# A change to a kernel

A Trainium2 kernel in raw Bass. Each change is traced through the code before it is run; then its result is given, and at the end why.

## The inputs

From the reference program:

~~~python
D_MODEL = 2048
BATCH = 1
SEQ = 256
DEPTH = 2
GRID_W = 64
CTX_LEN = 256
N_EVEN = (DEPTH + 1) // 2
N_ODD = DEPTH // 2
POOL_WINDOWS = (2, 4, 8, 16)
N_POOL = 4
POOL_W = D_MODEL // 2
POOL_GROUP = POOL_W // N_POOL
RWKV_W = D_MODEL // 2
RWKV_HEAD = 64
RWKV_HEADS = RWKV_W // RWKV_HEAD
LORA_W = 64
GN_EPS = 64e-5
ATT_HEADS = 16
HEAD_DIM = D_MODEL // ATT_HEADS
KV_HEADS = 4
GROUP = ATT_HEADS // KV_HEADS
ATT_W = ATT_HEADS * HEAD_DIM
KV_W = KV_HEADS * HEAD_DIM
AXIS_DIM = HEAD_DIM // 2
ROPE_THETA = 10000.0
Q_BLOCK = 128
EV_GATE_W = POOL_W + RWKV_W
EV_IN = POOL_W + 3 * RWKV_W + 4 * LORA_W + EV_GATE_W
EV_SPLITS = (POOL_W, POOL_W + RWKV_W, POOL_W + 2 * RWKV_W, POOL_W + 3 * RWKV_W,
             POOL_W + 3 * RWKV_W + 2 * LORA_W, POOL_W + 3 * RWKV_W + 4 * LORA_W)
OD_IN = ATT_W + 2 * KV_W + ATT_W
DEEPNORM_ALPHA = (2 * DEPTH) ** 0.25
DEEPNORM_BETA = (8 * DEPTH) ** -0.25
DEPTH_2 = 1
N_MEM = 256
D_MIX = D_MODEL
GROUP_W = D_MIX // 4
GLA_HEADS = 4
def setup_inputs(seed=0):
    out = dict(first_inputs(seed))
    for name, value in second_inputs(seed + 1).items():
        if name != "x":
            out[name + "_2"] = value
    return out
def setup_inputs(seed=0):
    import zlib
    import numpy as np
    out = dict(_drawn_inputs(seed))
    spreads = {}
    factors = {'c_ctx': 2.729,
     'mod_b': 8.0,
     'pool_scale': 8.0,
     'rw_mu_lora': 4.712,
     'rw_w2': 8.0,
     'rw_a0': 8.0,
     'rw_k_k': 8.0,
     'rw_k_a': 7.379,
     'rw_gn_g': 8.0,
     'rw_gn_b': 8.0,
     'q_norm_g': 8.0,
     'k_norm_g': 8.0,
     'gla_gk_b_2': 5.535,
     'gla_norm_g_2': 8.0,
     'hy_ffn_b1_2': 8.0,
     'hy_ffn_b2_2': 7.44,
     'hy_sin_freq_2': 8.0,
     'grp_norm_g_2': 4.238,
     'mem_norm_g_2': 8.0,
     'final_norm_g_2': 2.741}
    for name, (base, spread) in spreads.items():
        noise = np.random.default_rng([zlib.crc32(name.encode()), seed]).standard_normal(out[name].shape)
        drawn = base * np.exp(spread * noise) if base else spread * noise
        out[name] = __import__('jax').numpy.asarray(drawn.astype(out[name].dtype))
    for name, factor in factors.items():
        out[name] = (out[name] * factor).astype(out[name].dtype)
    return out
~~~

## The kernel

This version passes the check below. Parts that the changes do not touch are left out, as marked.

~~~python
from contextlib import ExitStack
import numpy as np
import concourse.bass as bass
from concourse import mybir
F32 = mybir.dt.float32
ALU = mybir.AluOpType
ACT = mybir.ActivationFunctionType
AXX = mybir.AxisListType.X
P = 128
D = 2048
KT = D // P
T = 256
SEQ2 = 2 * T
HPS = 8
NBANK = 8
RING = 3
PIECE = 2048
ALPHA = 4.0 ** 0.25
C1 = -0.5 * float(np.exp(-0.5))
GN_EPS = 64e-5
RMS_EPS = 1e-6
DFF = 5632
FT = DFF // P
TWO_PI = 2.0 * float(np.pi)
EV_R, EV_K, EV_V, EV_WD, EV_AD, EV_G = 1024, 2048, 3072, 4096, 4224, 4352
POOL_WINDOWS = (2, 4, 8, 16)
OD_K, OD_V, OD_G = 2048, 2560, 3072
W2_K, W2_V, W2_G, W2_LR, W2_F, W2_H, W2_S = 256, 512, 1024, 1536, 1568, 2080, 3616
def _pack(parts):
    at, cols, off = {}, [], 0
    for name, a in parts:
        a = np.asarray(a, np.float64)
        full = np.zeros((P, a.shape[1]))
        full[: a.shape[0]] = a
        at[name] = (off, a.shape[1])
        cols.append(full)
        off += a.shape[1]
    return np.concatenate(cols, 1).astype(np.float32), at
def constants_main():
    i = np.arange(P)
    same = (i[:, None] // 64) == (i[None, :] // 64)
# ... lines 42 to 58 left out
def constants_pool():
    t = np.arange(T)
    rows = []
    for w in POOL_WINDOWS:
        lo, hi = np.clip(t - w // 2, 0, T), np.clip(t - w // 2 + w, 0, T)
        rows.append(np.tile(1.0 / (hi - lo), (P, 1)))
    return _pack([(f"cnt{g}", r) for g, r in enumerate(rows)])
def constants_rope():
    inv = 10000.0 ** (-np.arange(0, 64, 2, dtype=np.float32) / np.float32(64))
    t = np.arange(T)
    ang = np.stack([(t // 64)[:, None] * inv, (t % 64)[:, None] * inv], 1).reshape(T, 64)
    cos = np.cos(ang).reshape(2, P, 64).transpose(1, 0, 2).reshape(P, 128)
    sin = np.sin(ang).reshape(2, P, 64).transpose(1, 0, 2).reshape(P, 128)
    return _pack([("cos", cos), ("sin", sin)])
def _rows(m):
    k = m.shape[0] // P
    return m.reshape(k, P, -1).transpose(1, 0, 2).reshape(P, -1)
# ... lines 76 to 112 left out
VECS = [
# ... lines 114 to 120 left out
VEC_AT = {}
# ... lines 122 to 128 left out
NVEC = _o
def lay_vectors(x):
    cols = [np.asarray(x[key], np.float32).reshape(-1, P).T for _, key, _ in VECS]
    cols.append(np.asarray(x["rw_mu_lora"], np.float32).reshape(2, 2, 64).transpose(0, 2, 1).reshape(P, 2))
    ffn = np.stack([np.asarray(x[k], np.float32).reshape(64)
                    for k in ("hy_sin_freq_2", "hy_ffn_b1_2", "hy_ffn_b2_2")], 1)
    cols.append(np.concatenate([ffn, ffn], 0))
    return np.ascontiguousarray(np.concatenate(cols, 1))
def lay_transposed(a, b):
    m = np.concatenate([np.asarray(a, np.float32)[0], np.asarray(b, np.float32)[0]], 0) if b is not None \
        else np.asarray(a, np.float32)[0]
    return np.ascontiguousarray(m.T.reshape(KT, P, m.shape[0]).transpose(1, 0, 2))
class Engine:
    def __init__(self, sem):
        self.sem, self.queue, self.count, self.seen = sem, [], 0, {}
    def wait(self, *tokens):
        for t in tokens:
            if t is None:
                continue
            if isinstance(t, list):
                self.wait(*t)
            elif self.seen.get(t[0].name, 0) < t[1]:
                self.seen[t[0].name] = t[1]
                self.queue.append(lambda e, t=t: e.wait_ge(t[0], t[1]))
    def do(self, make, *waits):
        self.wait(*waits)
        self.count += 1
        self.queue.append(lambda e: make(e).then_inc(self.sem, 1))
        return self.sem, self.count
    def quiet(self, make, *waits):
        self.wait(*waits)
        self.queue.append(make)
    def now(self):
        return (self.sem, self.count) if self.count else None
    def play(self, e):
        for f in self.queue:
            f(e)
class Bank:
    def __init__(self, ap):
        self.ap, self.free = ap, []
class Turn:
    def __init__(self, items):
        self.items, self.n = items, 0
    def next(self):
        self.n += 1
        return self.items[(self.n - 1) % len(self.items)]
class Space:
    def __init__(self, ap, base, end):
        self.ap, self.at, self.end = ap, base, end
    def take(self, n):
        a, self.at = self.at, self.at + n
        assert self.at <= self.end, (self.at, self.end)
        return self.ap[:, a:a + n]
def drain(gen):
    for _ in gen:
        pass
def program(nc, I, out, marks=None):
    ctx = ExitStack()
    with ctx:
        def sem(name):
            return ctx.enter_context(nc.semaphore(name))
        def sb(name, n):
            return ctx.enter_context(nc.sbuf_tensor(name, [P, n], F32))
        V, A, G, PE, S = (Engine(sem(f"s_{n}")) for n in ("dve", "act", "pool", "pe", "sp"))
        banks = [Bank(ctx.enter_context(nc.psum_tensor(f"bank{i}", [P, 512], F32))) for i in range(NBANK)]
        n_load = [0]
        def load(dst, src, *waits):
            n_load[0] += 1
            s = sem(f"s_ld{n_load[0]}")
            S.quiet(lambda e: e.dma_start(dst, src).then_inc(s, 16), *waits)
            return s, 16
        def mark(name, ap):
            if marks is not None:
                shp = list(ap.shape)
                o = nc.dram_tensor("dbg_" + name, shp, F32, kind="ExternalOutput").ap()
                sm = sem("s_dbg" + name)
                t = everyone()
                S.quiet(lambda e: e.dma_start(o, ap).then_inc(sm, 16), t)
                S.wait((sm, 16))
                for e in (V, A, G, PE):
                    e.wait((sm, 16))
                marks.append("dbg_" + name)
        def tt(E, o, a, b, op, *w):
            return E.do(lambda e: e.tensor_tensor(o, a, b, op), *w)
        def ts(E, o, a, s1, s2, op0, op1, *w):
            if op1 is None:
                return E.do(lambda e: e.tensor_scalar(o, a, s1, None, op0), *w)
            return E.do(lambda e: e.tensor_scalar(o, a, s1, s2, op0, op1), *w)
        def stt(o, a, s, b, op0, op1, *w):
            return V.do(lambda e: e.scalar_tensor_tensor(o, a, s, b, op0, op1), *w)
        def act(o, a, f, *w, scale=1.0, bias=0.0, accum=None):
            if accum is not None:
                return A.do(lambda e: e.activation(o, a, f, bias=bias, scale=scale, accum_out=accum), *w)
            return A.do(lambda e: e.activation(o, a, f, bias=bias, scale=scale), *w)
        def cp(E, o, a, *w):
            if E is A:
                return act(o, a, ACT.Copy, *w)
            return E.do(lambda e: e.tensor_copy(o, a), *w)
        def mm(o, l, r, start, stop, *w, last=False):
            f = lambda e: e.matmul(o, l, r, start=start, stop=stop)
            return PE.do(f, *w) if last else PE.quiet(f, *w)
        def tr(o, a, *w, last=False):
            f = lambda e: e.transpose(o, a, ident)
            return PE.do(f, *w) if last else PE.quiet(f, *w)
        MUL, ADD, SUB, POW = ALU.mult, ALU.add, ALU.subtract, ALU.pow
        cm_np, cm_at = constants_main()
        cp_np, cp_at = constants_pool()
        cr_np, cr_at = constants_rope()
        cx_np, cx_at = constants_mix()
        cm = sb("cm", cm_np.shape[1])
        vec = sb("vec", NVEC)
        vx = sb("vx", 16)
        smod = sb("smod", KT * 32)
        mrows = sb("mrows", 512)
        modv = sb("modv", 192)
        small = sb("small", 64)
        ring = sb("ring", RING * PIECE)
        free_words = 53140 - (cm_np.shape[1] + NVEC + 16 + KT * 32 + 512 + 192 + 64 + RING * PIECE)
        arena = sb("arena", free_words)
        def C(name, rows=P):
            a, n = cm_at[name]
            return cm[0:rows, a:a + n]
        def vcol(name, i):
            return vec[:, VEC_AT[name][0] + i:VEC_AT[name][0] + i + 1]
        ident = C("ident")
        nh = C("neghalf")
        def everyone():
            return [e.now() for e in (V, A, G, PE)]
        def all_wait(tokens):
            for e in (V, A, G, PE, ):
                e.wait(tokens)
        t_cm = load(cm[:], I["k_main"])
        t_vec = load(vec[:], I["k_vec"])
        slots = [{"sem": sem(f"s_w{i}"), "n": 0, "free": None} for i in range(RING)]
        slot_turn = Turn(list(range(RING)))
        def piece(src, n):
            i = slot_turn.next()
            s = slots[i]
            dst = ring[:, i * PIECE:i * PIECE + n]
            s["n"] += 16
            shaped = dst.rearrange("p (k n) -> p k n", k=src.shape[1])
            S.quiet(lambda e: e.dma_start(shaped, src).then_inc(s["sem"], 16), s["free"])
            return shaped, (s["sem"], s["n"]), s
        def w_src(w, k0, nk, c0, n):
            return w.rearrange("(k p) n -> p k n", p=P)[:, k0:k0 + nk, c0:c0 + n]
        def rows_out(act_t, kt, tiles, w, c0, n, turn, evac, act_tok):
            bs = [turn.next() for _ in tiles]
            nk = min(4, PIECE // n)
            k = 0
            while k < kt:
                m = min(nk, kt - k)
                ap, tok, s = piece(w_src(w, k, m, c0, n), m * n)
                for j in range(m):
                    for b, tl in zip(bs, tiles):
                        end = k + j == kt - 1
                        w8 = [tok, act_tok] + (b.free if k + j == 0 else [])
                        t = mm(b.ap[:, 0:n], act_t(k + j, tl), ap[:, j, :], k + j == 0, end, *w8,
                               last=end or (j == m - 1 and tl == tiles[-1]))
                        if end:
                            evac(b, tl, t)
                s["free"] = PE.now()
                k += m
                yield
        def feats_out(act_t, kt, ntok, w, c0, nf, turn, evac, act_tok):
            bs = [turn.next() for _ in range(nf)]
            n = nf * P
            nk = min(kt, PIECE // n)
            k = 0
            while k < kt:
                m = min(nk, kt - k)
                ap, tok, s = piece(w_src(w, k, m, c0, n), m * n)
                for j in range(m):
                    for f, b in enumerate(bs):
                        end = k + j == kt - 1
                        w8 = [tok, act_tok] + (b.free if k + j == 0 else [])
                        t = mm(b.ap[:, 0:ntok], ap[:, j, f * P:(f + 1) * P], act_t(k + j), k + j == 0, end, *w8,
                               last=end or (j == m - 1 and f == nf - 1))
                        if end:
                            evac(b, f, t)
                    if nf == 1 and j % 2 == 1:
                        if j == m - 1:
                            s["free"] = PE.now()
                        yield
                s["free"] = PE.now()
                k += m
                yield
        def rsqrt_col(o, a, mul, add, *w):
            t = ts(V, o, a, mul, add, MUL, ADD, *w)
            return tt(G, o, o, nh.to_broadcast(list(o.shape)), POW, t, t_cm)
        smv = smod[:].rearrange("p (k s) -> p k s", s=32)
        t_sz = V.do(lambda e: e.memset(smod[:], 0.0))
        cv = [vec[:, VEC_AT[n][0]:VEC_AT[n][0] + 16] for n in ("c", "c_ctx")]
        for i in range(2):
            t = act(vx[:, 0:16], cv[i], ACT.Tanh, t_vec, V.now(), scale=0.5)
            t = ts(V, vx[:, 0:16], vx[:, 0:16], 0.5, 0.5, MUL, ADD, t)
            t_sc = tt(V, smv[:, :, i], vx[:, 0:16], cv[i], MUL, t, t_sz)
        def modulation(l, turn):
            mv = modv[:, 96 * l:96 * l + 96].rearrange("p (f s) -> p f s", s=2)
            mb = vec[:, VEC_AT["mod_b"][0] + 48 * l:VEC_AT["mod_b"][0] + 48 * l + 48]
            for g in range(12):
                b = turn.next()
                for q in range(4):
                    ap, tok, s = piece(w_src(I["mod_w"][l], 4 * q, 4, g * 512, 512), 2048)
                    for j in range(4):
                        t = mm(b.ap[32 * j:32 * j + 32, :], smv[:, 4 * q + j, :], ap[:, j, :], q == 0, q == 3,
                               tok, t_sc, *(b.free if q == 0 else []), last=j == 3)
                    s["free"] = PE.now()
                    yield
                t = cp(A, mrows[:], b.ap[:], t, PE.now())
                b.free = [t]
                yield
                b = turn.next()
                for f in range(4):
                    t1 = mm(b.ap[:, 2 * f:2 * f + 2], mrows[:, f * P:f * P + P], C("pick"), True, True, t, t_cm, b.free,
                            last=f == 3)
                t1 = tt(V, mv[:, 4 * g:4 * g + 4, :], b.ap[:, 0:8].rearrange("p (f s) -> p f s", s=2),
                        mb[:, 4 * g:4 * g + 4].unsqueeze(2).to_broadcast([P, 4, 2]), ADD, t1)
                b.free = [t1]
            mod_tok[l] = ts(V, mv[:, 16:32, :], mv[:, 16:32, :], 1.0, None, ADD, None, t1)
        mod_tok = [None, None]
        def modcol(l, part, ft, side):
            i = 96 * l + (part * 16 + ft) * 2 + side
            return modv[:, i:i + 1]
        SHIFT, SCALE, GATE = 0, 1, 2
        CTX, LAT = 1, 0
        def side_of(seg):
            return CTX if seg == 0 else LAT
        turn_all = Turn(banks)
        sp = Space(arena, 0, free_words)
        hT = sp.take(KT * SEQ2).rearrange("p (k t) -> p k t", k=KT)
        mix_r = sp.take(8 * SEQ2).rearrange("p (k t) -> p k t", k=8)
        mark_mix = sp.at
        t_x = load(hT, I["k_xT"])
        w0h = small[:, 0:16]
        a0h = small[:, 16:32]
        omka = small[:, 32:40]
        v0 = lambda n, w: vec[:, VEC_AT[n][0]:VEC_AT[n][0] + w]
        t_d = ts(V, w0h, v0("w0", 16), 0.5, None, MUL, None, t_vec)
        t_d = ts(V, a0h, v0("a0", 16), 0.5, None, MUL, None, t_vec)
        t_der = ts(V, omka, v0("k_a", 8), -1.0, 1.0, MUL, ADD, t_vec)
        drain(modulation(0, turn_all))
        for ft in range(KT):
            for seg in range(2):
                E = (V, A)[(ft + seg) % 2]
                h = hT[:, ft, seg * T:(seg + 1) * T]
                sd = side_of(seg)
                if E is A:
                    act(h, h, ACT.Identity, t_x, mod_tok[0], scale=modcol(0, SCALE, ft, sd),
# ... lines 377 to 381 left out
        mark('h0', hT)
        big_turn = Turn(banks[0:1])
        side_turn = Turn(banks[1:2])
        unit_turns = [Turn(banks[2:5]), Turn(banks[5:8])]
        lora = [sp.take(256).rearrange("p (j n) -> p j n", j=2) for _ in range(2)]
        lora_sem = [sem(f"s_lora{i}") for i in range(2)]
        lora_tok = [None, None]
        lraw = sp.take(2 * 516)
# ... lines 390 to 392 left out
        def zero(ap, E=G):
            t_z.append(E.do(lambda e: e.memset(ap, 0.0)))
        def padded(ap):
            v = ap.rearrange("p (s t) -> p s t", s=2)
            zero(v[:, :, 0:1])
            zero(v[:, :, 257:258])
            return v
        wd_p, ad_p = padded(lraw[:, 0:516]), padded(lraw[:, 516:1032])
        def to_padded(dst):
            def evac(b, f, t):
                b.free = [act(dst[:, :, 1:257], b.ap[:, 0:512].rearrange("p (s t) -> p s t", s=2), ACT.Copy, t, t_z)]
            return evac
        hk = lambda k: hT[:, k, :]
        drain(feats_out(hk, KT, SEQ2, ev, EV_WD, 1, big_turn, to_padded(wd_p), t_h0))
        drain(feats_out(hk, KT, SEQ2, ev, EV_AD, 1, big_turn, to_padded(ad_p), t_h0))
        t_l = A.now()
        for j, (src, dst) in enumerate(((wd_p, tw), (ad_p, ta))):
            dv = dst.rearrange("p (s t) -> p s t", s=2)
            for d in range(2):
                r = slice(64 * d, 64 * d + 64)
                u = src[r, :, 1:257]
                nb = src[r, :, 0:256] if d == 0 else src[r, :, 2:258]
                t = tt(V, dv[r], nb, u, SUB, t_l, t_z)
                m0 = VEC_AT["mu_lora"][0] + j
# ... lines 417 to 425 left out
        mixr_tok = []
        def big(hp):
            par = hp % 2
            for j, nm in enumerate(("rw_w2", "rw_a2")):
                S.quiet(lambda e, j=j, nm=nm: e.dma_start(lora[par][:, j, :], I[nm][:, hp * P:hp * P + P])
                        .then_inc(lora_sem[par], 16), rkv_free[par])
            lora_tok[par] = (lora_sem[par], 32 * (hp // 2 + 1))
            for i, c0 in enumerate((EV_R, EV_K, EV_V)):
                dst = rkv[par][i]
                def evac(b, f, t, dst=dst):
                    b.free = [act(dst[:, :, 1:257], b.ap[:, 0:512].rearrange("p (s t) -> p s t", s=2),
                                  ACT.Copy, t, t_z, rkv_free[par])]
                yield from feats_out(hk, KT, SEQ2, ev, c0 + P * hp, 1, big_turn, evac, t_h0)
            rkv_tok[par] = A.now()
            def evac_g(b, f, t):
                t1 = act(sg[par], b.ap[:, 0:512], ACT.Tanh, t, V.now(), scale=0.5)
                sg_tok[par] = stt(sg[par], sg[par], 1.0, b.ap[:, 0:512], ADD, MUL, t1)
                b.free = [sg_tok[par]]
            yield from feats_out(hk, KT, SEQ2, ev, EV_G + 1024 + P * hp, 1, big_turn, evac_g, t_h0)
        class Slot:
            def __init__(self):
# ... lines 447 to 480 left out
        def c4(ap):
            return ap.rearrange("p (c t) -> p c t", c=4)
        def c2(ap):
            return ap.rearrange("p (c t) -> p c t", c=2)
        def head_rsqrt(s, b, sq, sums, eps, tok):
            q = b.ap[:, 508:512]
            for c in range(2):
                t = mm(q[:, 2 * c:2 * c + 2], sq[:, c * P:c * P + P], sums[:, 0:P:64], True, True, tok, t_cm, b.free,
                       last=c == 1)
            yield
# ... lines 491 to 498 left out
        def unit(d, hp, seg):
            s, turn, par = slot[d], unit_turns[d], hp % 2
            for E in (V, A, G, PE):
                E.wait(s.fence)
            src = rkv[par]
            t_in = rkv_tok[par]
            mus = [vcol("mu", (d * 3 + i) * 8 + hp) for i in range(3)]
            w_i = d * 8 + hp
            E3v = [s.E[:, 256 * i:256 * i + 256] for i in range(3)]
            tok = {}
            for i, nm in enumerate("rkv"):
                u = src[i][:, seg, 1:257]
                nb = src[i][:, seg, 0:256] if d == 0 else src[i][:, seg, 2:258]
                tg = tt(G, E3v[i], nb, u, SUB, t_in, t_z)
                tok[nm] = stt((s.r, s.k, s.v)[i], E3v[i], mus[i], u, MUL, ADD, tg, t_vec)
            b = turn.next()
            r64 = slice(64 * d, 64 * d + 64)
# ... lines 516 to 540 left out
            yield
            t = ts(V, s.kk, s.k, vcol("k_k", hp), None, MUL, None, tok["k"], t_vec)
            t_sq = tt(G, s.sq, s.kk, s.kk, MUL, t)
            b = turn.next()
# ... lines 545 to 547 left out
            t_bb = tt(V, s.bb, s.kk, s.ag, MUL, t_kk, t_ag)
            t = ts(V, s.t1, s.ag, vcol("k_a", hp), omka[:, hp:hp + 1], MUL, ADD, t_ag, t_der)
            t_kp = tt(V, s.kp, s.k, s.t1, MUL, t, tok["k"])
            t_A = stt(s.AR[:, :, 0, :], c2(s.kk), -1.0, c2(E3v[1]), MUL, MUL, t_kk, t_e)
            t_R = tt(G, s.AR[:, :, 1, :], c2(s.r), c2(E3v[0]), MUL, t_e, tok["r"])
            t_E2D = tt(G, c4(s.E2D), c4(E3v[2]), s.dc[:, 0:4].unsqueeze(2).to_broadcast([P, 4, 64]), MUL, t_e2, t_dc)
            for h in range(2):
# ... lines 555 to 562 left out
            SI = cm[:, cm_at[f"s{d}"][0]:cm_at[f"s{d}"][0] + 256]
# ... lines 564 to 594 left out
            for c in range(2):
                t = tr(b.ap[:, 256 + c * P:256 + c * P + P], s.v[:, c * P:c * P + P], tok["v"], last=c == 1)
            t_XA = cp(A, s.X[:, :, :, 0:64], b.ap[:, 0:256].rearrange("p (c h n) -> p c h n", c=2, h=2), t)
            t_Vt = cp(A, s.Vt, b.ap[:, 256:512].rearrange("p (c h n) -> p c h n", c=2, h=2))
# ... lines 599 to 653 left out
            for x in range(4):
                c, h = divmod(x, 2)
                r = slice(64 * h, 64 * h + 64)
                o = b.ap[r, 256 + c * P:256 + c * P + P]
                mm(o, s.X[:, c, h, 64:128], s.LR[:, c, h, 1, :], True, False)
                t = mm(o, s.Vt[:, c, h, :], s.KR[:, c, h, 1, :], False, True, last=x == 3)
            t_Q = tt(V, c2(Q), c2(b.ap[:, 0:256]), s.AR[:, :, 1, :], ADD, t)
            t_Y0 = cp(A, Y0, b.ap[:, 256:512], t, t_Q)
# ... lines 662 to 669 left out
            for x in range(4):
                c, h = divmod(x, 2)
                r = slice(64 * h, 64 * h + 64)
                for q in range(2):
                    o = b.ap[r, 256 + (2 * c + q) * 64:256 + (2 * c + q) * 64 + 64]
                    mm(o, s.BD[:, c, h, 64 * q:64 * q + 64], s.X[:, c, h, 64:128], True, False)
                    t = mm(o, s.KD[:, c, h, 64 * q:64 * q + 64], s.Vt[:, c, h, :], False, True, last=x == 3 and q == 1)
            for h in range(2):
                r = slice(64 * h, 64 * h + 64)
# ... lines 679 to 683 left out
            yield
            if seg == 0:
                t_S = V.do(lambda e: e.memset(s.S[s.cur], 0.0))
            else:
                old, s.cur = s.S[s.cur], 1 - s.cur
                t_S = ts(V, s.S[s.cur], old, s.dc[:, 4:5], None, MUL, None, t_dc, V.now())
            by = turn.next()
            bs = turn.next()
            for n in range(4):
                c = 3 - n if d else n
                Sc, Sn = s.S[s.cur], s.S[1 - s.cur]
                if not (seg == 1 and n == 3):
                    t = mm(bs.ap[:, c * P:c * P + P], s.Gb[:, c, :], Sc, True, True, t_S, t_G, t_H, bs.free, last=True)
                t_y = mm(by.ap[:, c * 64:c * 64 + 64], Sc, Q[:, c * 64:c * 64 + 64], True, True,
                         t_S, t_Q, by.free, last=True)
                if not (seg == 1 and n == 3):
                    t_S = tt(V, Sn, bs.ap[:, c * P:c * P + P], s.Hb[:, c, :], ADD, t, t_y)
                    bs.free = [t_S]
                    s.cur = 1 - s.cur
                yield
            y, yc, sq = s.Pm[1][:, 256:512], s.PT[0][:, 0:256], s.PT[0][:, 256:512]
            t = tt(V, y, by.ap[:, 0:256], Y0, ADD, t_y, t_Y0)
            by.free = [t]
            b = turn.next()
            t_rk = stt(s.t1, s.r, vcol("r_k", hp), s.kp, MUL, MUL, tok["r"], t_kp)
            mm(b.ap[:, 0:256], C("mean_bd"), y, True, True, t, b.free)
            t = mm(b.ap[:, 256:512], C("ones_bd"), s.t1, True, True, t_rk, last=True)
            t_c = tt(V, yc, y, b.ap[:, 0:256], SUB, t)
            t = act(sq, yc, ACT.Square, t_c)
            t_b = tt(V, s.t1, b.ap[:, 256:512], s.v, MUL)
            b.free = [t_b]
            yield
            b = turn.next()
            t = yield from head_rsqrt(s, b, sq, C("mean_bd"), GN_EPS, t)
            t = tt(V, yc, yc, b.ap[:, 0:256], MUL, t, t_c)
            b.free = [t]
            t = ts(V, yc, yc, vcol("gn_g", w_i), vcol("gn_b", w_i), MUL, ADD, t, t_vec)
            o_tok[d].append(tt(V, o_d[d][:, cols], yc, s.t1, ADD, t, t_b, o_free))
            s.fence = everyone()
            yield
        o_tok = [[], []]
        o_free = []
        side = modulation(1, side_turn)
        drain(big(0))
        for hp in range(HPS):
            def lane(d):
                yield from unit(d, hp, 0)
                yield from unit(d, hp, 1)
            o_tok[0], o_tok[1] = [], []
            gens = [lane(0), lane(1)] + ([big(hp + 1)] if hp + 1 < HPS else [])
            n = 0
            while gens:
                n += 1
                if n % 4 == 0:
                    next(side, None)
                for g in list(gens):
                    try:
                        next(g)
                    except StopIteration:
                        gens.remove(g)
            rkv_free[hp % 2] = everyone()
            t = tt(V, o_d[0], o_d[0], o_d[1], ADD, o_tok[0], o_tok[1])
            t = stt(mix_r[:, hp, :], o_d[0], 0.5, sg[hp % 2], MUL, MUL, t, sg_tok[hp % 2])
            o_free = [t]
            mixr_tok = [t]
        print("SP", sp.at, free_words)
        fence = everyone()
        all_wait(fence)
        sp.at = mark_mix
        mix_p = sp.take(8 * SEQ2).rearrange("p (k t) -> p k t", k=8)
        cpool = sp.take(cp_np.shape[1])
        poolw = sp.take(2048).rearrange("p (g k n) -> p g k n", g=4, k=2)
        t_cp = load(cpool, I["k_pool"], fence)
        t_pw = load(poolw, I["pool_w"][0].rearrange("g (k p) n -> p g k n", p=P), fence)
        t_x0 = None
        PADW = 272
        apad = [sp.take(2 * PADW).rearrange("p (s t) -> p s t", s=2) for _ in range(4)]
        t_z2 = [G.do(lambda e, a=a: e.memset(a, 0.0)) for a in apad]
        pooled = [sp.take(512).rearrange("p (s t) -> p s t", s=2) for _ in range(2)]
        sgp = [sp.take(512) for _ in range(2)]
        sgq = sp.take(512)
        x_tm = sp.take(4 * D).rearrange("p (t n) -> p t n", t=4)
        t_xtm = [load(x_tm[:, 0:2, :], I["ctx"][0].rearrange("(t p) n -> p t n", p=P), fence),
                 load(x_tm[:, 2:4, :], I["x"][0].rearrange("(t p) n -> p t n", p=P), fence)]
        pool_turn = Turn(banks)
        t_pl = None
        t_mixp = None
        ps_h = small[:, 48:56]
        t_psh = ts(V, ps_h, v0("pool_scale", 8), 0.5, None, MUL, None, t_vec)
        for ft in range(8):
            g, w = ft // 2, POOL_WINDOWS[ft // 2]
            u, sa, sbb = apad[0], apad[1], apad[2]
            def evac_a(b, f, t):
                b.free = [act(u[:, :, 8:264], b.ap[:, 0:512].rearrange("p (s t) -> p s t", s=2), ACT.Copy,
                              t, t_z2, V.now())]
            drain(feats_out(hk, KT, SEQ2, ev, P * ft, 1, pool_turn, evac_a, t_h0))
            t = A.now()
            t = tt(V, sa[:, :, 1:272], u[:, :, 0:271], u[:, :, 1:272], ADD, t, t_z2)
            src, dst, reach = sa, sbb, 1
            n = 2
            while n < w:
                lo, hi = reach, reach
                t = tt(V, dst[:, :, 8:264], src[:, :, 8 - lo:264 - lo], src[:, :, 8 + hi:264 + hi], ADD, t) if n * 2 == w \
                    else tt(V, dst[:, :, 4:268], src[:, :, 4 - lo:268 - lo], src[:, :, 4 + hi:268 + hi], ADD, t)
                src, dst = dst, src
                reach *= 2
                n *= 2
            cnt = cpool[:, cp_at[f"cnt{g}"][0]:cp_at[f"cnt{g}"][0] + T].unsqueeze(1).to_broadcast([P, 2, T])
            pm = pooled[ft % 2]
            t = tt(V, pm, src[:, :, 8:264], cnt, MUL, t, t_cp, PE.now())
            t_pl = tt(V, pm, pm, u[:, :, 8:264], SUB, t)
            def evac_gp(b, f, t, ft=ft):
                t1 = act(sgq, b.ap[:, 0:512], ACT.Tanh, t, V.now(), scale=0.5)
                b.free = [stt(sgp[ft % 2], sgq, 1.0, b.ap[:, 0:512], ADD, MUL, t1)]
            drain(feats_out(hk, KT, SEQ2, ev, EV_G + P * ft, 1, pool_turn, evac_gp, t_h0))
            if ft % 2:
                for i in range(2):
                    b = pool_turn.next()
                    for k in range(2):
                        t = mm(b.ap[:], poolw[:, g, k, i * P:i * P + P], pooled[k].rearrange("p s t -> p (s t)"),
                               k == 0, k == 1, t_pl, t_pw, b.free, last=k == 1)
                    t_mixp = stt(mix_p[:, ft - 1 + i, :], b.ap[:], ps_h[:, ft - 1 + i:ft + i], sgp[i], MUL, MUL,
                                 t, V.now())
                    b.free = [t_mixp]
        drain(side)
        mark('mix_r', mix_r)
        mark('mix_p', mix_p)
        def gate_rows(l, side, dst, turn, tmp, *w):
            for q in range(4):
                b = turn.next()
                for j in range(4):
                    ft = 4 * q + j
                    t = ts(V, tmp[:, j * P:j * P + P], ident, modcol(l, GATE, ft, side), None, MUL, None,
                           mod_tok[l], t_cm, PE.now(), *w)
                for j in range(4):
                    tm = mm(b.ap[:, j * P:j * P + P], C("ones"), tmp[:, j * P:j * P + P], True, True, t, b.free,
                            last=j == 3)
                b.free = [cp(A, dst[:, q * 512:q * 512 + 512], b.ap[:], tm, *w)]
            return A.now()
        def layer_norm_rows(xt, g_bc, b_bc, st, *w):
            t = None
            for q in range(4):
                t = V.do(lambda e, q=q: e.bn_stats(st[:, 6 * q:6 * q + 6], xt[:, q * 512:q * 512 + 512]), *w)
            t = V.do(lambda e: e.bn_aggr(st[:, 24:26], st[:, 0:24]), t)
            t = rsqrt_col(st[:, 26:27], st[:, 25:26], 1.0, RMS_EPS, t)
            t = ts(V, xt, xt, st[:, 24:25], st[:, 26:27], SUB, MUL, t)
            t = tt(V, xt, xt, g_bc, MUL, t)
            return tt(V, xt, xt, b_bc, ADD, t)
        fence = everyone()
        gbc = [sp.take(D) for _ in range(2)]
        lng, lnb = sp.take(D), sp.take(D)
        dtmp = sp.take(512)
        lnst = sp.take(64)
        row = lambda ap: ap.unsqueeze(0).to_broadcast([P, ap.shape[0]])
        t_ln = [load(lng, row(I["ln_g"][0]), fence), load(lnb, row(I["ln_b"][0]), fence)]
        t_g = [gate_rows(0, CTX, gbc[0], turn_all, dtmp), gate_rows(0, LAT, gbc[1], turn_all, dtmp)]
        mixk = lambda k, tl: (mix_p[:, k, :] if k < 8 else mix_r[:, k - 8, :])[:, tl * P:tl * P + P]
        def resid(n0):
            def evac(b, tl, t):
                xs = x_tm[:, tl, n0:n0 + 512]
                t1 = tt(V, b.ap[:], b.ap[:], gbc[tl // 2][:, n0:n0 + 512], MUL, t, t_g)
                b.free = [stt(xs, xs, ALPHA, b.ap[:], MUL, ADD, t1, t_xtm)]
            return evac
        for n in range(4):
            drain(rows_out(mixk, KT, [0, 1, 2, 3], I["ev_w_out"][0], n * 512, 512, turn_all, resid(n * 512),
                           [t_mixp] + mixr_tok))
        h1 = hT
        for tl in range(4):
# ... lines 852 to 871 left out
        x_l = x_tm[:, 2:4, :]
        sp.at = KT * SEQ2
        xk = sp.take(2 * D).rearrange("p (t n) -> p t n", t=2)
        t = cp(G, xk[:, 0, :], x_l[:, 0, :], fence)
# ... lines 876 to 893 left out
        def to_rows(dst, n0):
            def evac(b, tl, t):
                b.free = [cp((A, V)[tl % 2], dst(tl)[:, n0:n0 + 512], b.ap[:], t)]
            return evac
        drain(rows_out(h1k, KT, [0, 1, 2, 3], od, OD_K, 512, turn_all, to_rows(lambda tl: ksb[:, tl, :], 0), t_h1))
        t_k = [V.now(), A.now()]
        drain(rows_out(h1k, KT, [0, 1, 2, 3], od, OD_V, 512, turn_all, to_rows(lambda tl: vsb[:, tl, :], 0), t_h1))
        t_v = [V.now(), A.now()]
        def head_norm(buf, nh_, gain, tl, rope, st, tok):
            n = nh_ * P
            hv = lambda ap: ap[:, 0:n].rearrange("p (h n) -> p h n", h=nh_)
            t = tt(V, rtmp[0][:, 0:n], buf, buf, MUL, tok, G.now(), V.now())
            t = V.do(lambda e: e.tensor_reduce(st[:, 0:nh_], hv(rtmp[0]), AXX, ADD), t)
            t = rsqrt_col(st[:, 0:nh_], st[:, 0:nh_], 1.0 / P, RMS_EPS, t)
            t = tt(V, hv(buf), hv(buf), st[:, 0:nh_].unsqueeze(2).to_broadcast([P, nh_, P]), MUL, t)
            t = tt(V, hv(buf), hv(buf), gain.unsqueeze(1).to_broadcast([P, nh_, P]), MUL, t, t_r)
            if rope is None:
                return t
            sp5 = lambda ap, half: ap.rearrange("p (h x q n) -> p h x q n", x=2, q=2, n=32)[:, :, :, half, :]
            tab = lambda nm, x: crope[:, cr_at[nm][0] + rope * 64 + 32 * x:cr_at[nm][0] + rope * 64 + 32 * x + 32] \
                .unsqueeze(1).to_broadcast([P, nh_, 32])
            half = lambda ap: ap[:, 0:n // 2].rearrange("p (h x n) -> p h x n", x=2, n=32)
            for x in range(2):
                x1, x2 = sp5(buf, 0)[:, :, x], sp5(buf, 1)[:, :, x]
                c, s = tab("cos", x), tab("sin", x)
                a0, a1, a2 = (half(r)[:, :, x] for r in rtmp)
                a3 = half(rtmp[0][:, n // 2:])[:, :, x] if n == D else half(rtmp[0][:, 1024:])[:, :, x]
                t1 = tt(V, a0, x1, c, MUL, t)
                t2 = tt(G, a1, x2, s, MUL, t, t_r)
# ... lines 923 to 935 left out
        for n in range(4):
            drain(rows_out(h1k, KT, [2, 3], od, n * 512, 512, turn_all, to_rows(lambda tl: qsb[:, tl - 2, :], n * 512),
                           t_h1))
        t_q = [V.now(), A.now()]
        hl = lambda k: h1[:, k, T:2 * T]
        def silu_to(dst, tmp):
            def evac(b, f, t):
                t1 = act(tmp, b.ap[:, 0:T], ACT.Tanh, t, V.now(), scale=0.5)
                b.free = [stt(dst(f), tmp, 1.0, b.ap[:, 0:T], ADD, MUL, t1)]
            return evac
        gtmp = sp.take(T)
        tq = [head_norm(qsb[:, tl, :], 16, qg, tl, tl, st1, t_q) for tl in range(2)]
        for n in range(4):
            drain(feats_out(hl, KT, T, od, OD_G + 512 * n, 4, turn_all, silu_to(lambda f, n=n: gF[:, 4 * n + f, :], gtmp),
                            t_h1))
        t_gF = V.now()
# ... lines 952 to 963 left out
        def softmax_rows(b, n, dst, scale, st, *w):
            t = V.do(lambda e: e.reduce_max(st[:, 0:1], b.ap[:, 0:n], AXX), *w)
            t = ts(V, st[:, 1:2], st[:, 0:1], -scale, None, MUL, None, t)
            t = act(dst, b.ap[:, 0:n], ACT.Exp, t, scale=scale, bias=st[:, 1:2], accum=st[:, 2:3])
            b.free = [t]
            t = V.do(lambda e: e.reciprocal(st[:, 3:4], st[:, 2:3]), t)
            return ts(V, dst, dst, st[:, 3:4], None, MUL, None, t)
# ... lines 971 to 1010 left out
        def resid1(n0):
            def evac(b, tl, t):
                xs = xk[:, tl, n0:n0 + 512]
                t1 = tt(V, b.ap[:], b.ap[:], gb1[:, n0:n0 + 512], MUL, t, t_gb)
                b.free = [stt(xs, xs, ALPHA, b.ap[:], MUL, ADD, t1, t_xk)]
            return evac
        for n in range(4):
            drain(rows_out(lambda k, tl: gF[:, k, tl * P:tl * P + P], KT, [0, 1], I["od_w_out"][0], n * 512, 512,
                           turn_all, resid1(n * 512), t_o))
        for tl in range(2):
# ... lines 1021 to 1023 left out
        all_wait(fence)
        sp.at = 0
        hF = sp.take(KT * T).rearrange("p (k t) -> p k t", k=KT)
        mF = sp.take(KT * T).rearrange("p (k t) -> p k t", k=KT)
        sp.at = KT * SEQ2 + 2 * D
        rtm = sp.take(2 * D).rearrange("p (t n) -> p t n", t=2)
        st2 = sp.take(64)
        mark2 = sp.at
        def normed(dst, x, g0, turn, *w):
            tn = []
            for tl in range(2):
                c = st2[:, 4 * tl:4 * tl + 1]
                r = st2[:, 4 * tl + 1:4 * tl + 2]
                t = act(rtm[:, tl, :], x[:, tl, :], ACT.Square, *w, PE.now(), accum=c)
                t = rsqrt_col(r, c, 1.0 / D, RMS_EPS, t)
                tn.append(ts((V, G)[tl], rtm[:, tl, :], x[:, tl, :], r, None, MUL, None, t, G.now()))
# ... lines 1040 to 1058 left out
        def X_(name, k=None, rows=P):
            a, n = cx_at[name]
            if k is None:
                return cx[0:rows, a:a + n]
            return cx[:, a + k * T:a + (k + 1) * T]
        mark3 = sp.at
        wi = I["w_in_2"][0]
        hfk = lambda k: hF[:, k, :]
# ... lines 1067 to 1074 left out
        def ev_qk(b, f, t):
            b.free = [act(qk[:, f, :], b.ap[:, 0:T], ACT.Copy, t, scale=0.125 if f < 2 else 1.0)]
        drain(feats_out(hfk, KT, T, wi, 0, 4, turn_all, ev_qk, t_h))
        t_qk = A.now()
        for n in range(2):
            drain(rows_out(hfr, KT, [0, 1], wi, W2_V + 512 * n, 512, turn_all, to_rows(lambda tl: vg[:, tl, :], 512 * n),
                           t_h))
        t_vg = [V.now(), A.now()]
        bl = [turn_all.next() for _ in range(2)]
        ap, tok, s_ = piece(w_src(wi, 0, KT, W2_LR, 32), KT * 32)
        for d in range(2):
            for k in range(KT):
                t = mm(bl[d].ap[0:16, 0:T], ap[:, k, 16 * d:16 * d + 16], hF[:, k, :], k == 0, k == KT - 1,
                       tok, t_h, bl[d].free, last=k == KT - 1)
            bl[d].free = [cp(A, lr[d][0:16, :], bl[d].ap[0:16, 0:T], t)]
        s_["free"] = PE.now()
        t_lr = A.now()
        gk = sp.take(T)
# ... lines 1093 to 1101 left out
        b_o = [turn_all.next() for _ in range(2)]
        others = Turn([b for b in banks if b not in b_o])
        zq = sp.take(2 * 2 * T).rearrange("p (a h t) -> p a h t", a=2, h=2)
        t_zq = G.do(lambda e: e.memset(zq, 0.0))
# ... lines 1106 to 1109 left out
        stz = [sp.take(4 * P).rearrange("p (h n) -> p h n", h=4) for _ in range(2)]
        opened = [False] * 2
        gla_last = [None]
        oacc = sp.take(2 * 512).rearrange("p (t n) -> p t n", t=2)
        t_oacc = [None, None]
        for d in range(2):
            for hp in range(2):
                fz = everyone()
                all_wait(fz)
                q_, k_ = qk[:, hp, :], qk[:, 2 + hp, :]
                b = others.next()
                t = mm(b.ap[:, 0:T], gkw[d][0:16, hp * P:hp * P + P], lr[d][0:16, :], True, True, t_gk, t_lr, b.free,
                       last=True)
                gbcol = vcol("gk_b", d * 2 + hp)
                t = ts(V, gk, b.ap[:, 0:T], gbcol, None, ADD, None, t)
                b.free = [t]
# ... lines 1126 to 1168 left out
                for c in range(4):
                    for h in range(2):
                        r = slice(64 * h, 64 * h + 64)
                        hd_ = 2 * hp + h
                        t = mm(bu.ap[r, c * P:c * P + P], kdz[:, c // 2, h, c % 2, :],
                               vg[:, c // 2, hd_ * P:hd_ * P + P], True, True, t_kt, t_vg, bu.free, last=c == 3 and h == 1)
                order = [3, 2, 1, 0] if d else [0, 1, 2, 3]
                sts = gx.rearrange("p (c n) -> p c n", c=8)
# ... lines 1177 to 1181 left out
                for h in range(2):
                    hd_ = 2 * hp + h
                    for c in range(2):
                        b = others.next()
# ... lines 1186 to 1196 left out
        for tl in range(2):
# ... lines 1198 to 1208 left out
            t = stt(oa, oa, 0.5, sq_, MUL, MUL, t)
        def to_mix(src, f0, gain, turn, *w):
            for j in range(0, 4, 2):
                b = turn.next()
                for i in range(2):
                    for tl in range(2):
                        t = tr(b.ap[:, (2 * i + tl) * P:(2 * i + tl + 1) * P], src(tl)[:, (j + i) * P:(j + i + 1) * P],
                               b.free, *w, last=i + tl == 2)
                for i in range(2):
                    kw = {} if gain is None else {"scale": vcol("grp_g", gain * 4 + j + i)}
                    t1 = act(mF[:, f0 + j + i, :], b.ap[:, i * T:i * T + T], ACT.Copy, t, **kw)
                b.free = [t1]
            return A.now()
        t_mix = [to_mix(lambda tl: oacc[:, tl, :], 0, None, others, t)]
        fence = everyone()
        all_wait(fence)
        sp.at = mark3
        uf = sp.take(4 * T).rearrange("p (g t) -> p g t", g=4)
        def to_feats(dst):
            def evac(b, f, t):
                b.free = [cp((A, V)[f % 2], dst(f), b.ap[:, 0:T], t)]
            return evac
# ... lines 1231 to 1245 left out
        def rms_512(src_bank, dst, col, *w):
            t = act(dst, src_bank, ACT.Square, *w, accum=st2[:, col:col + 1])
            t = rsqrt_col(st2[:, col + 1:col + 2], st2[:, col:col + 1], 1.0 / 512, RMS_EPS, t)
            return ts(V, dst, src_bank, st2[:, col + 1:col + 2], None, MUL, None, t)
# ... lines 1250 to 1263 left out
        sp.at = mark3
        def conv3(dst, src, wname, i, n, tmp, *w):
            t = ts(V, dst, src[:, 0:T], vcol(wname, i), None, MUL, None, *w)
            t = stt(dst, src[:, 1:T + 1], vcol(wname, n + i), dst, MUL, ADD, t)
            return stt(dst, src[:, 2:T + 2], vcol(wname, 2 * n + i), dst, MUL, ADD, t)
# ... lines 1269 to 1292 left out
        b.free = [t_d4]
# ... lines 1294 to 1296 left out
        sp.at = mark3
# ... lines 1298 to 1311 left out
        hint = hi_.bitcast(mybir.dt.int32)
        def sine(dst, src, bias_i, b, t):
            f0 = VEC_AT["ffn"][0]
            t = ts(V, dst, src, vec[0:64, f0 + bias_i:f0 + bias_i + 1], vec[0:64, f0:f0 + 1], ADD, MUL, t)
# ... lines 1316 to 1357 left out
        for m, dst, side in (("hc", Hr, 0), ("hb", Hb_, 1), ("hd", Hd, 0)):
# ... lines 1359 to 1368 left out
        sp.at = keep
# ... lines 1370 to 1373 left out
            def ev_h(b, f, t, n=n):
                t = act(uhp[f][:, 1:257], b.ap[:, 0:T], ACT.Copy, t, t_zu, V.now())
                b.free = [t]
                conv3(ucv[:, 4 * n + f, :], uhp[f], "hyw", 4 * n + f, 12, None, t)
# ... lines 1378 to 1432 left out
        sp.at = mark2
        def add_to_x(n0):
            def evac(b, tl, t):
                xs = xk[:, tl, n0:n0 + 512]
                b.free = [tt(V, xs, xs, b.ap[:], ADD, t)]
            return evac
# ... lines 1439 to 1456 left out
            def ev_v(b, tl, t, n=n):
                b.free = [cp((A, V)[tl], vR[:, tl, n * 512:n * 512 + 512], b.ap[:], t, t_m)]
# ... lines 1459 to 1469 left out
        for h in range(4):
            toks = []
            for qt in range(2):
                b = turn_all.next()
                for j in range(4):
                    t = mm(b.ap[:, 0:T], qF[:, 4 * h + j, qt * P:qt * P + P], kF[:, 4 * h + j, :], j == 0, j == 3,
                           t_qF, t_kF, b.free, last=j == 3)
                V.wait(PE.now())
                A.wait(PE.now())
                toks.append(softmax_rows(b, T, pX[qt], float(512) ** -0.5, st2[:, 32 + 4 * qt:36 + 4 * qt], t))
            b = turn_all.next()
# ... lines 1481 to 1501 left out
        sp.at = mark2
# ... lines 1503 to 1510 left out
            def ev_up(b, f, t, n=n):
                fv = ff[:, 4 * n + f, :]
                b.free = [stt(fv, fv, 0.5, b.ap[:, 0:T], MUL, MUL, t, t_g_)]
# ... lines 1514 to 1531 left out
        def _(e):
            S.play(e)
        @block.vector
        def _(e):
            V.play(e)
        @block.scalar
        def _(e):
            A.play(e)
        @block.gpsimd
        def _(e):
            G.play(e)
        @block.tensor
        def _(e):
            PE.play(e)
_WEIGHTS = ["x", "ctx", "mod_w", "ln_g", "ln_b", "ev_w_in", "ev_w_out", "pool_w", "rw_w2", "rw_a2", "od_w_in", "od_w_out",
# ... lines 1547 to 1549 left out
def kernel(**inputs):
# ... lines 1551 to 1564 left out
    for n, a in host.items():
        arrays[f"in_{n}"] = a
        aps[n] = nc.dram_tensor(f"in_{n}", a.shape, F32, kind="ExternalInput").ap()
    out = nc.dram_tensor("out_0", (1, T, D), F32, kind="ExternalOutput").ap()
# ... lines 1569 to 1572 left out
~~~

## The check

Each version is built for the chip and then run in the instruction-level simulator with its race detector on. The run must end, and the outputs must be finite and agree with the reference within bounds. A version can fail by a data race, a semaphore race, a deadlock, NaN or inf, wrong values, a read of memory that it has not written, or a refusal by the build. The simulator fills memory that was never written with NaN and refuses most reads of bytes that still belong to an earlier tile. The race detector takes semaphore waits and drains, with what follows from them, as order. Queue order serves between TensorE's matmuls and transposes, except in the row-tile case below; on another engine it does not order a compute instruction's write after an earlier compute instruction's read, whatever the distance. It also counts as data races, when nothing orders them, two engines on one PSUM bank and 32-partition quadrant, reads included; two matmuls from different row tiles of one tiling mode into one bank and quadrant; and two Pool instructions in which different Q7 cores both read or both write the same 16 partitions, the cores being counted from each operand's start partition. A wait on an engine's compute instruction covers its earlier compute instructions. Most reads of SBUF or PSUM bytes last written under another tensor's name are refused, padding included.

## Change 1, to the kernel above

~~~diff
--- before.py
+++ after.py
@@ -305,7 +305,7 @@
                                last=end or (j == m - 1 and f == nf - 1))
                         if end:
                             evac(b, f, t)
-                    if nf == 1 and j % 2 == 1:
+                    if nf == 1:
                         if j == m - 1:
                             s["free"] = PE.now()
                         yield
@@ -730,17 +730,20 @@
                 yield from unit(d, hp, 0)
                 yield from unit(d, hp, 1)
             o_tok[0], o_tok[1] = [], []
-            gens = [lane(0), lane(1)] + ([big(hp + 1)] if hp + 1 < HPS else [])
+            gens = [lane(0), lane(1)]
+            nxt_big = big(hp + 1) if hp + 1 < HPS else iter(())
             n = 0
             while gens:
-                n += 1
-                if n % 4 == 0:
-                    next(side, None)
                 for g in list(gens):
                     try:
                         next(g)
                     except StopIteration:
                         gens.remove(g)
+                    if n % 8 in (1, 4, 6) or next(nxt_big, 0) == 0:
+                        next(side, None)
+                    n += 1
+            print("ROUNDS", n)
+            drain(nxt_big)
             rkv_free[hp % 2] = everyone()
             t = tt(V, o_d[0], o_d[0], o_d[1], ADD, o_tok[0], o_tok[1])
             t = stt(mix_r[:, hp, :], o_d[0], 0.5, sg[hp % 2], MUL, MUL, t, sg_tok[hp % 2])
~~~

### Trace

1. The diff, hunk by hunk.
 - Hunk 1, `feats_out`: `if nf == 1 and j % 2 == 1:` becomes `if nf == 1:`. The generator now yields after every k-tile. It touches the issue order around bank 0 (`big_turn`) and how long a ring slot stays in use.
 - Hunk 2a: `big(hp + 1)` leaves `gens` and becomes `nxt_big`, or `iter(())` for the last hp.
 - Hunk 2b: `next(side, None)` is no longer taken once every 4 rounds. It runs after a lane step when `n % 8 in (1, 4, 6)` or when `next(nxt_big, 0) == 0`. It touches bank 1, `mrows`, `modv`, the three `ring` slots and `s_w0` to `s_w2`.
 - Hunk 2c: `n` counts lane steps; a print and `drain(nxt_big)` are added.

2. Python mechanics. Does `next(nxt_big, 0) == 0` misread a yielded value? `big` delegates to `feats_out`, whose bare `yield` gives None, and None == 0 is False. An exhausted generator gives 0, so `side` then advances. `drain` of a finished generator or of `iter(())` does nothing. The loop removes finished lanes from `gens` while walking a copy. This closes.

3. Yields in `feats_out` with nf = 1. Here n = 128, nk = min(16, 2048 // 128) = 16, so m = 16 and one `piece` covers the whole group. The old code yielded at j = 1, 3, ..., 15 and once after, 9 times in all, with the last k-tile issued in step 8. The new code yields at j = 0 to 15 and once after, 17 times. The last k-tile is issued in step 16, and only there does `if j == m - 1: s["free"] = PE.now()` run. The first 15 steps leave `s["free"]` as it was before this piece was taken.

4. Completeness of `big(hp + 1)`. It now needs 4 × 17 = 68 yields. `unit` yields in left-out lines, so the number of lane steps cannot be formed. `drain(nxt_big)` issues the rest before `rkv_free[hp % 2] = everyone()`, so the next hp finds `rkv_tok` and `sg_tok` set. This closes whatever the count is.

5. Bank 0 while the group stands open. Do side or lane matmuls disturb the accumulation? `side_turn` is bank 1 and `unit_turns` are banks 2-4 and 5-7. The Trainium skill's PSUM page confines a starting matmul's clear to the bank it writes, so bank 0's partial sums survive. This closes.

6. `mrows` and bank 1 under a faster `side`. `t = cp(A, mrows[:], b.ap[:], t, PE.now())` waits for the earlier picking matmuls, which precede it on PE. Those matmuls wait on the copy, and `b.free = [t1]` guards the next group. More frequent steps do not remove these waits.

7. The ring is the remaining shared resource. `piece` does `i = slot_turn.next()`, then `S.quiet(..., s["free"])`. It does not check whether the slot's current user has finished; it waits only on whatever token `s["free"]` holds. A third `piece` call after a piece was taken returns to that same slot. The old loop must then be checked for consistency. A big piece spans 8 rounds, and `n % 4 == 0` gives exactly two side steps in any 8 consecutive rounds, so at most two pieces. Each round runs side first, and big's last step sets `s["free"]`, so a third take comes later. The passing code fits RING = 3 exactly.

8. New loop by hand at hp = 0. Let the first piece of `big(1)` take slot s.
 - n = 0: lane 0 steps; 0 is not in (1, 4, 6), so big steps: `piece` on slot s, k-tile 0.
 - n = 1: lane 1 steps, then side: `piece` on slot s+1, q = 0.
 - n = 2 and 3: big, k-tiles 1 and 2.
 - n = 4: side: `piece` on slot s+2, q = 1.
 - n = 5: big, k-tile 3.
 - n = 6: side: `piece` on slot s+3 mod 3 = s, q = 2.
 At n = 6 big has issued only k-tiles 0 to 3. Tiles 4 to 15 still lie in slot s as `ap[:, j, :]`.

9. Does a wait hold back the DMA taken at n = 6? At that moment `slots[s]["free"]` is still the token of the slot's earlier user, since big sets it only at j = 15. The DMA for big's own piece already waited on that token, so `Engine.wait` finds `self.seen` high enough and emits nothing. Between the two DMAs, the S queue waits only on the frees of slots s+1 and s+2. These were last used by the two preceding pieces, inside `drain(big(0))`, the last of them its gate piece. Their tokens name PE instructions issued before k-tile 0 of `big(1)`. No wait on S covers any matmul of the new group.

10. Do the lanes add one? `E.wait(s.fence)` runs over V, A, G and PE, not S. The `lora` DMAs wait on `rkv_free[par]`, which comes from earlier work, and at n = 0 they precede big's own piece on S. Nothing orders S behind the new matmuls.

11. Result in memory. The DMA at n = 6 writes `ring[:, s * 2048:(s + 1) * 2048]`, all 2048 words. The earlier DMA writes the same words and matmuls k = 0 to 15 read them, with no order to the second write. The Trainium skill's DMA page states that two DMAs are not ordered by sharing an issuing engine or queue, so even the two writes are unordered. Big's later matmuls wait only for `(s["sem"], s["n"])` as captured at n = 0, which does not stop the overwrite. PE order makes it worse: k-tiles 4 to 15 are queued after side's q = 2 matmuls, which wait for the second DMA. Those tiles therefore read `mod_w` data as weights for r.

12. The semaphore. Both DMAs add 16 to the same `s_w` semaphore without the first being observed by S. Big's wait for the first value could be met by a mixture of increments, the hazard the DMA page describes for two DMAs in flight on one semaphore. This is a second fault from the same cause. The increments follow the DMA's writes, so the conflicting access comes first.

13. A middle trip. Sixteen big steps take about 25 lane steps, 9 or 10 of them side steps. `modulation` takes a piece on 4 of every 5 nexts, so seven or eight side pieces pass through three slots during one big piece. The collision recurs until `side` runs out, and none of it depends on the unseen lane yields beyond the first few steps. For the last hp, `iter(())` leaves only side, so no collision arises there.

14. Forecast. The generators, banks, `mrows` and the drain hold. The ring slot is refilled while big's accumulation still reads it, on every schedule. The semaphore race and the wrong r, k, v and gate values follow from the same refill. The first failure to expect is a data race on the ring between the second weight DMA and the earlier DMA or the matmuls of `big(1)`.

Verdict before the run: it fails with a data race (chance of passing: 3 in 100).

### Result

The version failed with a data race.

~~~text
RaceCondition: Single-core race (core 0)
WRITE(ring) without proper synchronization with prior op WRITE(ring) that updates s_w0 to 304, but this WRITE only waited on s_w0 >= 288. Both are SDMA packets (numbered per (queue, engine) ring, over the whole run, in the order their producers registered them): prior is packets on HWDGE queue of SP (qSPDynamicHW) engines 0,1,2,3,4,5,6,7,8,9,10,11,12,13,14,15 (#61 on engine 0); current is packets on HWDGE queue of SP (qSPDynamicHW) engines 0,1,2,3,4,5,6,7,8,9,10,11,12,13,14,15 (#64 on engine 0): same ring (engine 0), but no packet from #61 up to (not including) #64 carries DMB or WB, and a bit [cut]
Prior Instruction I-165 :  SP DMACopy wait:S[s_pe]>=64 out=[dt.float32@ring_set:[[6144, 128], [128, 16], [1, 128]]] in=[dt.float32@in_ev_w_in_set+1152:[[6400, 128], [819200, 16], [1, 128]]] queue=qSPDynamicHW mode=Copy oob_is_err=True cce_op=AluOpType.bypass single_packet=False ant_dge_precooked=True  update:S[s_w0]+=16
Current Instruction I-170 :  SP DMACopy out=[dt.float32@ring_set:[[6144, 128], [512, 4], [1, 512]]] in=[dt.float32@in_mod_w_set+18874368:[[6144, 128], [786432, 4], [1, 512]]] queue=qSPDynamicHW mode=Copy oob_is_err=True cce_op=AluOpType.bypass single_packet=False ant_dge_precooked=True  update:S[s_w0]+=16
~~~

## Trying a fix

Steps 8 and 9 found this: I-165 is the first piece of `big(1)` (`s_w0` to 304, behind `s_pe` >= 64), I-170 is `side` with q = 2, both on `ring` slot 0. A repair can make `piece` pass over a slot that `feats_out` still holds across its yields.

~~~diff
--- before.py
+++ after.py
@@ -264,4 +264,6 @@
         def piece(src, n):
             i = slot_turn.next()
+            while slots[i].get("open"):
+                i = slot_turn.next()
             s = slots[i]
             dst = ring[:, i * PIECE:i * PIECE + n]
@@ -298,4 +300,5 @@
                 m = min(nk, kt - k)
                 ap, tok, s = piece(w_src(w, k, m, c0, n), m * n)
+                s["open"] = True
                 for j in range(m):
                     for f, b in enumerate(bs):
@@ -311,4 +314,5 @@
                         yield
                 s["free"] = PE.now()
+                s["open"] = False
                 k += m
                 yield
~~~

Only `feats_out` holds a piece across a yield, and only one such generator runs beside `side`, so at most one of three slots is passed over and the search ends. Every refill then waits on a token behind the slot's last matmul, which also orders the `s_w` increments. Waits still name only earlier issued instructions, so no cycle arises, and no space is added. The remaining risk is a second fault in left-out lines that the denser interleaving exposes. Chance of passing: 91 in 100.

The patched version passed the check.

The run confirms that passing over a held slot removes the race and uncovers no second fault; the patched version was not run on a chip. The patch cures the fault and keeps the yield after every k-tile and the new loop. While `big` holds a slot, side pieces share the other two. The slot also stays passed over through one yield after its last matmul. No other place needs mending in the printed lines.

## Why change 1 failed

The deciding rule is from the Trainium skill's DMA page: a shared queue does not order two DMAs' writes. A wait that has the first DMA's completion behind it orders them. The slot's readers need more: the refill must wait on a token that covers the last of them. The passing kernel was protected by its cadence alone: at most two side pieces fell between taking a big piece and setting its free token.

A chip would be harmed: by the DMA page either write may land last, and big's later tiles still read that slot (not run).

The trace in hindsight. The forecast was right. Steps 8 and 9 decided it.

Step 11 is false in two clauses. It leaves the matmuls k = 0 to 15 "with no order to the second write", which holds only for tiles 0 to 3; tiles 4 to 15 come after that write, behind the side matmuls on PE. The other clause is "Those tiles therefore read `mod_w` data". The side matmuls before them on PE wait for `s_w0` at 320, so both DMAs are complete, but the two writes are unordered and, until `side` refills slot 0 again, either one's bytes can remain. Step 14's wrong values were not run.

Step 12's second fault, mixed increments on one semaphore, was not reported. The patched version lacks it, because a slot is refilled only after matmuls that waited for its earlier value.

Step 10 names `rkv_free`, whose start value is not printed. Its conclusion holds whatever that value is: a wait on it stands before I-165 on S and can name only work issued before the matmuls of `big(1)`.

To carry over. When a change alters how generators that share a buffer ring interleave, count the slots taken between a piece's DMA and the line that sets its free token. If the ring wraps before that line, the refill waits on a stale token.
